# A change to a kernel

A Trainium2 kernel in raw Bass for eight cores. Each change is traced through the code before it is run; then its result is given, and at the end why.

## The inputs

From the reference program:

~~~python
D_MODEL = 1024
BATCH = 8
SEQ = 2048
DEPTH = 1
DEC_BATCH = 128
DEC_SEQ = 4
PAST_LEN = 16384
D_MIX = D_MODEL
D_CONV = D_MIX // 2
D_POOL = D_MIX - D_CONV
POOL_WINDOWS = (2, 4, 8, 16)
N_POOL_GROUPS = len(POOL_WINDOWS)
POOL_GC = D_POOL // N_POOL_GROUPS
POOL_MAX = max(POOL_WINDOWS)
CONV_W = 3
D_IN = 4 * D_CONV + 2 * D_POOL
EPS = 1e-6
def setup_inputs(seed: int = 0) -> dict:
    key = jax.random.key(seed)
    ks = jax.random.split(key, 12)
    f32 = jnp.float32
    x_prompt = jax.random.normal(ks[0], (BATCH, SEQ, D_MODEL), f32)
    x_sample = jax.random.normal(ks[1], (DEC_BATCH, DEC_SEQ, D_MODEL), f32)
    state_conv = jax.random.normal(ks[2], (DEPTH, DEC_BATCH, CONV_W - 1, D_CONV), f32)
    state_pool = jax.random.normal(ks[3], (DEPTH, DEC_BATCH, POOL_MAX - 1, D_POOL), f32)
    norm_g = 1.0 + 0.02 * jax.random.normal(ks[4], (DEPTH, D_MODEL), f32)
    w_in = jax.random.normal(ks[5], (DEPTH, D_MODEL, D_IN), f32) * D_MODEL ** -0.5
    conv_w = jax.random.normal(ks[6], (DEPTH, CONV_W, D_CONV), f32) * CONV_W ** -0.5
    pool_w = jax.random.normal(ks[7], (DEPTH, N_POOL_GROUPS, POOL_GC, POOL_GC), f32) * POOL_GC ** -0.5
    pool_scale = 1.0 + 0.02 * jax.random.normal(ks[8], (DEPTH, D_POOL), f32)
    w_out = jax.random.normal(ks[9], (DEPTH, D_MIX, D_MODEL), f32) * D_MIX ** -0.5
    final_g = 1.0 + 0.02 * jax.random.normal(ks[10], (D_MODEL,), f32)
    return {"x_prompt": x_prompt, "x_sample": x_sample,
            "state_conv": state_conv, "state_pool": state_pool,
            "norm_g": norm_g, "w_in": w_in, "conv_w": conv_w, "pool_w": pool_w,
            "pool_scale": pool_scale, "w_out": w_out, "final_g": final_g}
~~~

## The kernel

This version passes the check below. Parts that the changes do not touch are left out, as marked.

~~~python
import contextlib
import numpy as np
import concourse.bass as bass
import concourse.mybir as mybir
from concourse.bass_utils import run_bass_kernel_spmd
F32 = mybir.dt.float32
BF16 = mybir.dt.bfloat16
AF = mybir.ActivationFunctionType
ALU = mybir.AluOpType
N_CORES = 8
D = 1024
NKC = 8
SEQ = 2048
NS = 16
TPOS = 4
EPS = 1e-6
COL_B, COL_C, COL_U, COL_ZA, COL_V, COL_ZB = 0, 512, 1024, 1536, 2048, 2560
COLS = {"b": COL_B, "c": COL_C, "u": COL_U, "za": COL_ZA, "v": COL_V, "zb": COL_ZB}
WINDOWS = (2, 4, 8, 16)
GS_DOWN = (3, 2, 1, 0)
S = 4
NXS = 8
NH = 3
W_PIECES = [[(COL_V + 128 * g, 128)] for g in GS_DOWN] + [[(COL_ZB, 512)]] + [
# ... lines 25 to 38 left out
W_TABLE, W_RNG, W_TOT = _w_in_layout()
class Count:
    def __init__(self, sem, keys):
        self.sem = sem
        self.keys = list(keys)
        self.number = {k: i + 1 for i, k in enumerate(self.keys)}
        self.raised = 0
    def n(self, key):
        return self.number[key]
    def up(self, key):
        assert self.keys[self.raised] == key, (self.keys[self.raised], key)
        self.raised += 1
        return self.sem
class Steps:
    def __init__(self, sem):
        self.sem = sem
        self.n = 0
    def up(self):
        self.n += 1
        return self.sem
class Engine:
    def __init__(self, e):
        self.e = e
        self.seen = {}
    def wait_ge(self, sem, value):
        if self.seen.get(sem.name, 0) < value:
            self.seen[sem.name] = value
            self.e.wait_ge(sem, value)
def build_program():
    nc = bass.Bass("TRN2", target_bir_lowering=False)
    def din(name, shape):
        return nc.dram_tensor(name, list(shape), F32, kind="ExternalInput")
    def dout(name, shape):
        return nc.dram_tensor(name, list(shape), F32, kind="ExternalOutput")
    xp = din("xp", [SEQ, D]).ap()
    xs_d = din("xs", [NS * TPOS, D]).ap()
    sc_d = din("sc", [2 * NS, 512]).ap()
    sp_d = din("sp", [15 * NS, 512]).ap()
    ng_d = din("ng", [128, D]).ap()
    win_d = din("w_in", [128, W_TOT]).ap()
    cw_d = din("cw", [128, 12]).ap()
    pw_d = din("pw", [4, 128, 128]).ap().rearrange("g c d -> c g d")
    psc_d = din("psc", [128, 4]).ap()
    wout_d = din("w_out", [128, NKC * D]).ap()
    fg_d = din("fg", [128, D]).ap()
    yp = dout("yp", [SEQ, D]).ap()
    ys_d = dout("ys", [NS * TPOS, D]).ap()
    ncp_d = dout("ncp", [2, 512]).ap()
# ... lines 87 to 89 left out
    with contextlib.ExitStack() as es:
        def sb(name, shape, dt=F32):
            return es.enter_context(nc.sbuf_tensor(name, list(shape), dt))
        def ps(name, shape, dt=F32):
            return es.enter_context(nc.psum_tensor(name, list(shape), dt))
        def sem(name):
            return es.enter_context(nc.semaphore(name))
        w_in = sb("w_in_bf", [128, W_TOT], BF16)
        w_out = sb("w_out_bf", [128, 2, NKC, 512], BF16)
        pw = sb("pw_bf", [128, 4, 128], BF16)
        gb = sb("gb", [128, D])
        fgb = sb("fgb", [128, D])
        cw = sb("cw_sb", [128, 12])
        psc = sb("psc_sb", [128, 4])
        ident_bf = sb("ident_bf", [128, 128], BF16)
        ident_f = sb("ident_f", [128, 128])
        invcnt = sb("invcnt", [128, 16])
        neghalf = sb("neghalf", [128, 1])
        tmpfix = sb("tmpfix", [128, 16])
        xt = [sb(f"xt{i}", [128, D]) for i in range(NXS)]
        xt_s = sb("xt_s", [128, D])
        xsb = [sb(f"xsb{i}", [128, D], BF16) for i in range(2)]
        hT = [sb(f"hT{i}", [128, NKC, 512], BF16) for i in range(2)]
        hT_s = sb("hT_s", [128, NKC, 64], BF16)
        NSUB = 17
        ssx = sb("ssx", [128, NSUB])
        rx = sb("rx", [128, NSUB])
# ... lines 117 to 135 left out
        pT = ps("pT", [128, 1024], BF16)
        pP = [ps(f"pP{i}", [128, 512]) for i in range(4)]
        pW = ps("pW", [128, 512])
        pO = [ps("pO0", [128, 512]), ps("pO1", [128, 512])]
        pT3 = pT[:].rearrange("p (k t) -> p k t", k=NKC)
        pO0b3 = pO[0].bitcast(BF16)[:].rearrange("p (k t) -> p k t", k=NKC)
        def rows(gs):
            return 64 if gs == 16 else 128
        def xtile(gs):
            return xt_s if gs == 16 else xt[gs % NXS]
        def ntok(b):
            return 64 if b == S else 512
        def unit(b):
            return 16 if b == S else 1
        def hT_of(b):
            return hT_s if b == S else hT[b % 2]
        def mix_of(b):
            return mix_s if b == S else mix
        def pooled_of(b, g):
            return pooledS[g] if b == S else pooled[g]
        def cu(b, j, lo, hi):
            return cu_ext_s[:, j, lo:hi] if b == S else cu_ext[j][:, lo:hi]
        def vx(b, g, lo, hi):
            return v_ext_s[:, g, lo:hi] if b == S else v_ext[g][:, lo:hi]
        def v_new(b, g):
            return vx(b, g, 15 * unit(b), 15 * unit(b) + ntok(b))
        def cu_new(b, j):
            return cu(b, j, 2 * unit(b), 2 * unit(b) + ntok(b))
        def sbz_of(b, g):
            return sbz_s[:, g, :] if b == S else sbz[g][:, :]
        def sa_of(b, j):
            return sa_s[:, :] if b == S else sa[j % 2][:, :]
        def A_of(b, j):
            return Ab_s[:, :] if b == S else Ab[j % 2][:, :]
        GROUP = {0: (0, S), 1: (1,), 2: (2,), 3: (3,)}
        CHUNKS = []
# ... lines 172 to 176 left out
        PLACE = {c: i for i, c in enumerate(CHUNKS)}
        SUBS = [0, 1, 2, 3, 16] + list(range(4, 16))
        OUTS = [0, 1, 16, 2, 3] + list(range(4, 16))
        BG = [(x, g) for b in range(4) for x in GROUP[b] for g in GS_DOWN]
        BJ = [(x, j) for b in range(4) for j in range(4) for x in GROUP[b]]
        PB = [(b, g) for b in range(4) for g in GS_DOWN]
        PJ = [(b, j) for b in range(4) for j in range(4)]
        SQ = ["warm"] + [("x", gs) for gs in SUBS[:5]] + [("x", gs) for gs in range(4, 8)]
        SQ += [("h", gs) for gs in OUTS[:5]]
        SQ += [("x", gs) for gs in range(8, 12)] + [("h", gs) for gs in range(4, 8)]
        SQ += [("x", gs) for gs in range(12, 16)] + [("h", gs) for gs in range(8, 16)]
        pe_tr = Count(sem("pe_tr"), SUBS)
        pe_ch = Count(sem("pe_ch"), CHUNKS)
        pe_pw = Count(sem("pe_pw"), PB[:4] + [(S, "all")] + PB[4:])
        pe_out = Count(sem("pe_out"), [(gs, h) for gs in OUTS for h in range(2)])
        pe_st = Count(sem("pe_st"), [0, 1, 2, 3, 4, "cs", "vs0", "vs1", "vp", "cp"])
        a_sq = Count(sem("a_sq"), SQ)
        a_ev = Count(sem("a_ev"), [gs for gs in SUBS if gs not in (1, 3)])
        a_ch = Count(sem("a_ch"), [c for c in CHUNKS if c[1] in ("v", "zb", "u", "za")])
        a_t1 = Count(sem("a_t1"), BJ)
        a_st = Count(sem("a_st"), [0, 1, 2, 3, 4, "cs", "vs0", "vs1", "vp", "cp"])
        d_init = Count(sem("d_init"), ["halo"])
        d_xs = Count(sem("d_xs"), [0, 1, 2, 3, 16] + list(range(8, 16)))
        d_ev = Count(sem("d_ev"), [1, 3])
        d_ch = Count(sem("d_ch"), [c for c in CHUNKS if c[1] in ("c", "b")])
        d_pl = Count(sem("d_pl"), BG)
        d_vr = Count(sem("d_vr"), PB[:12])
# ... lines 204 to 206 left out
        d_th = Count(sem("d_th"), [(gs, h) for gs in OUTS for h in range(2)])
        d_ty = Count(sem("d_ty"), OUTS)
        d_own = Steps(sem("d_own"))
        p_id = Count(sem("p_id"), ["neghalf", "bf", "f"])
        p_rx = Count(sem("p_rx"), SUBS)
        p_xs = Count(sem("p_xs"), range(4, 8))
        p_sum = Count(sem("p_sum"), BG)
# ... lines 214 to 217 left out
        m_g = sem("m_g")
        m_const = sem("m_const")
# ... lines 220 to 222 left out
        m_w = [sem(f"m_w{k}") for k in range(len(W_PIECES))]
        m_wo = [sem(f"m_wo{h}") for h in range(2)]
        m_y = [sem(f"m_y{i}") for i in range(NH)]
        def evac(chunk):
            return a_ch if chunk[1] in ("v", "zb", "u", "za") else d_ch
        def x_landed(gs):
            return (m_xs, 16) if gs == 16 else (m_x[gs % NXS], 16 * (gs // NXS + 1))
        def hslot(gs):
            return OUTS.index(gs) % NH
        def stores_of_slot(gs):
            return OUTS.index(gs) // NH
        block = es.enter_context(nc.Block())
        @block.tensor
        def _(t):
            pe = Engine(t)
            def transposes(gs, q, alt=False):
                m = rows(gs)
                bank = pO0b3 if alt else pT3
                if gs in (4, 5, 6, 7):
                    pe.wait_ge(p_xs.sem, p_xs.n(gs))
                else:
                    pe.wait_ge(d_xs.sem, d_xs.n(gs))
                pe.wait_ge(p_id.sem, p_id.n("bf"))
                if alt and gs == 3:
                    pe.wait_ge(d_ev.sem, d_ev.n(1))
                if not alt and a_ev.n(gs) > 1:
                    pe.wait_ge(a_ev.sem, a_ev.n(gs) - 1)
                for kc in range(NKC):
                    ins = t.transpose(out=bank[:, kc, 0:m], in_=xsb[q][0:m, kc * 128:(kc + 1) * 128],
                                      identity=ident_bf[0:m, 0:m])
                ins.then_inc(pe_tr.up(gs), 1)
            def project(b, kind, i):
                c = (b, kind, i)
                place = PLACE[c]
                n = ntok(b)
                bank = pP[place % 4]
                if place >= 4:
                    was = CHUNKS[place - 4]
                    pe.wait_ge(evac(was).sem, evac(was).n(was))
                piece, off, width = W_TABLE[COLS[kind] + 128 * i]
                pe.wait_ge(m_w[piece], 16)
                if kind == "v":
                    for gs in ([16] if b == S else range(4 * b, 4 * b + 4)):
                        if gs in (1, 3):
                            pe.wait_ge(d_ev.sem, d_ev.n(gs))
                        else:
                            pe.wait_ge(a_ev.sem, a_ev.n(gs))
                for kc in range(NKC):
                    ins = t.matmul(bank[:, 0:n], lhsT=w_in[:, off + kc * width:off + kc * width + 128],
                                   rhs=hT_of(b)[:, kc, 0:n], start=(kc == 0), stop=(kc == NKC - 1))
                ins.then_inc(pe_ch.up(c), 1)
            def state_in(i):
                bank = pO[(i + 1) % 2]
                pe.wait_ge(m_stin, 48)
                pe.wait_ge(p_id.sem, p_id.n("f"))
                if i == 1:
                    pe.wait_ge(d_ev.sem, d_ev.n(3))
                if i >= 2:
                    pe.wait_ge(a_st.sem, a_st.n(i - 2))
                if i < 4:
                    t.transpose(out=bank[:, 0:128], in_=hsb[0][:, i * 128:(i + 1) * 128], identity=ident_f[:, :])
                    t.transpose(out=bank[:, 128:240], in_=hsb[0][0:112, 512 + i * 128:512 + (i + 1) * 128],
                                identity=ident_f[0:112, 0:112]).then_inc(pe_st.up(i), 1)
                else:
                    for j in range(4):
                        ins = t.transpose(out=bank[:, j * 32:(j + 1) * 32], in_=hsb[1][0:32, j * 128:(j + 1) * 128],
                                          identity=ident_f[0:32, 0:32])
                    ins.then_inc(pe_st.up(i), 1)
            def pool_map(b, g):
                pe.wait_ge(d_pl.sem, d_pl.n((b, g)))
                pe.wait_ge(m_pw, 16)
                if (b, g) != (0, 3):
                    before = (S, 0) if (b, g) == (1, 3) else PB[PB.index((b, g)) - 1]
                    pe.wait_ge(d_yb.sem, d_yb.n(before))
                t.matmul(pW[:, :], lhsT=pw[:, g, :], rhs=pooled[g][:, :], start=True,
                         stop=True).then_inc(pe_pw.up((b, g)), 1)
            def pool_map_sample():
                pe.wait_ge(d_pl.sem, d_pl.n((S, 0)))
                pe.wait_ge(d_yb.sem, d_yb.n((0, 0)))
                for g in GS_DOWN:
                    ins = t.matmul(pW[:, g * 64:(g + 1) * 64], lhsT=pw[:, g, :], rhs=pooledS[g][:, :], start=True,
                                   stop=True)
                ins.then_inc(pe_pw.up((S, "all")), 1)
# ... lines 306 to 330 left out
            def state_out_sample(part):
# ... lines 332 to 343 left out
                else:
                    pe.wait_ge(a_st.sem, a_st.n("cs"))
                    for g in range(4):
                        ins = t.transpose(out=pP[2][0:112, g * 128:(g + 1) * 128], in_=v_ext_s[:, g, 192:304],
                                          identity=ident_f[:, :])
                    ins.then_inc(pe_st.up("vs1"), 1)
            def state_out_prompt():
                for g in range(4):
                    ins = t.transpose(out=pP[0][0:15, g * 128:(g + 1) * 128], in_=v_ext[g][:, 512:527],
                                      identity=ident_f[:, :])
                ins.then_inc(pe_st.up("vp"), 1)
                for j in range(4):
                    ins = t.transpose(out=pP[1][0:2, j * 128:(j + 1) * 128], in_=cu_ext[j][:, 512:514],
                                      identity=ident_f[:, :])
                ins.then_inc(pe_st.up("cp"), 1)
            for gs in range(4):
                transposes(gs, gs % 2, alt=(gs % 2 == 1))
            for g in GS_DOWN:
                project(0, "v", g)
                if g == 3:
# ... lines 364 to 405 left out
        def _(t):
            act = Engine(t)
            def square(kind, gs):
                m = rows(gs)
                if kind == "x":
                    act.wait_ge(*x_landed(gs))
                else:
                    act.wait_ge(d_th.sem, d_th.n((gs, 1)))
                act.wait_ge(a_sq.sem, a_sq.n((kind, gs)) - 1)
                src = xtile(gs) if kind == "x" else hsb[hslot(gs)]
                dst = ssx if kind == "x" else ssh
                t.activation(out=junk[0:m, :], in_=src[0:m, :], func=AF.Square,
                             accum_out=dst[0:m, gs:gs + 1]).then_inc(a_sq.up((kind, gs)), 1)
            def evacuate(gs):
                m = rows(gs)
                act.wait_ge(pe_tr.sem, pe_tr.n(gs))
                c0 = 0 if gs == 16 else (gs % 4) * 128
                dst = hT_of(S if gs == 16 else gs // 4)
                t.activation(out=dst[:, :, c0:c0 + m], in_=pT3[:, :, 0:m],
                             func=AF.Copy).then_inc(a_ev.up(gs), 1)
            def bank_of(c):
                return pP[PLACE[c] % 4][:, 0:ntok(c[0])]
            def take_v(b, g):
                c = (b, "v", g)
                act.wait_ge(pe_ch.sem, pe_ch.n(c))
                if b == 0:
                    act.wait_ge(d_init.sem, d_init.n("halo"))
                elif b != S:
                    act.wait_ge(d_vr.sem, d_vr.n((b - 1, g)))
                t.activation(out=v_new(b, g), in_=bank_of(c), func=AF.Copy).then_inc(a_ch.up(c), 1)
            def take_zb(b, g):
                c = (b, "zb", g)
                act.wait_ge(pe_ch.sem, pe_ch.n(c))
                if b not in (0, S):
                    act.wait_ge(d_yb.sem, d_yb.n((b - 1, g)))
                t.activation(out=sbz_of(b, g), in_=bank_of(c), func=AF.Silu).then_inc(a_ch.up(c), 1)
            def take_u(b, j):
                c = (b, "u", j)
                act.wait_ge(pe_ch.sem, pe_ch.n(c))
                if b == 0:
                    act.wait_ge(d_init.sem, d_init.n("halo"))
                elif b != S:
                    act.wait_ge(d_cr.sem, d_cr.n((b - 1, j)))
                t.activation(out=cu_new(b, j), in_=bank_of(c), func=AF.Copy).then_inc(a_ch.up(c), 1)
            def sa_A_free(b, j):
                if b == S:
                    return (S, j - 1) if j > 0 else None
                if j >= 2:
                    return (b, j - 2)
                return (b - 1, j + 2) if b > 0 else None
            def take_za(b, j):
                c = (b, "za", j)
                act.wait_ge(pe_ch.sem, pe_ch.n(c))
                if sa_A_free(b, j):
                    act.wait_ge(d_ya.sem, d_ya.n(sa_A_free(b, j)))
                t.activation(out=sa_of(b, j), in_=bank_of(c), func=AF.Silu).then_inc(a_ch.up(c), 1)
            def first_tap(b, j):
                act.wait_ge(d_ch.sem, d_ch.n((b, "c", j)))
                act.wait_ge(m_const, 48)
                if b == S:
                    act.wait_ge(a_st.sem, a_st.n(4))
                if sa_A_free(b, j):
                    act.wait_ge(d_ya.sem, d_ya.n(sa_A_free(b, j)))
                t.activation(out=A_of(b, j), in_=cu(b, j, 0, ntok(b)), func=AF.Copy,
                             scale=cw[:, 3 * j:3 * j + 1]).then_inc(a_t1.up((b, j)), 1)
            def state_in(i):
                bank = pO[(i + 1) % 2]
                act.wait_ge(pe_st.sem, pe_st.n(i))
                if i < 4:
                    t.activation(out=v_ext_s[:, i, 0:240], in_=bank[:, 0:240],
                                 func=AF.Copy).then_inc(a_st.up(i), 1)
                else:
                    t.activation(out=cu_ext_s[:, :, 0:32], in_=bank[:, 0:128].rearrange("p (j c) -> p j c", j=4),
                                 func=AF.Copy).then_inc(a_st.up(i), 1)
            def state_out(key, dst, src, gs):
                act.wait_ge(pe_st.sem, pe_st.n(key))
                act.wait_ge(d_th.sem, d_th.n((gs, 1)))
                t.activation(out=dst, in_=src, func=AF.Copy).then_inc(a_st.up(key), 1)
            act.wait_ge(p_id.sem, p_id.n("neghalf"))
            t.activation(out=junk[:, 0:1], in_=neghalf[:, 0:1], func=AF.Silu).then_inc(a_sq.up("warm"), 1)
            for gs in SUBS[:5]:
                square("x", gs)
            evacuate(0)
            evacuate(2)
            for g in GS_DOWN:
                take_v(0, g)
                if g == 3:
# ... lines 493 to 542 left out
        def _(t):
            dve = Engine(t)
            def normalise(gs, q):
                m = rows(gs)
                dve.wait_ge(p_rx.sem, p_rx.n(gs))
                dve.wait_ge(m_g, 16)
                if gs in (2, 3):
                    dve.wait_ge(pe_tr.sem, pe_tr.n(gs - 2))
                elif gs == 16:
                    dve.wait_ge(pe_tr.sem, pe_tr.n(2))
                elif gs >= 8:
                    dve.wait_ge(pe_tr.sem, pe_tr.n(gs - 2))
                t.scalar_tensor_tensor(out=xsb[q][0:m, :], in0=xtile(gs)[0:m, :], scalar=rx[0:m, gs:gs + 1],
                                       in1=gb[0:m, :], op0=ALU.mult, op1=ALU.mult).then_inc(d_xs.up(gs), 1)
            def evacuate(gs):
                dve.wait_ge(pe_tr.sem, pe_tr.n(gs))
                t.tensor_copy(out=hT[0][:, :, gs * 128:(gs + 1) * 128],
                              in_=pO0b3[:, :, :]).then_inc(d_ev.up(gs), 1)
            def pool_diff(b, g):
                w = WINDOWS[g]
                u = unit(b)
                dve.wait_ge(p_sum.sem, p_sum.n((b, g)))
                first = t.scalar_tensor_tensor(
                    out=pooled_of(b, g)[:, :], in0=wsb[w][:, 15 * u:15 * u + ntok(b)], scalar=1.0 / w,
                    in1=v_new(b, g), op0=ALU.mult, op1=ALU.subtract)
                if b != 0:
                    first.then_inc(d_pl.up((b, g)), 1)
                else:
                    first.then_inc(d_own.up(), 1)
                    dve.wait_ge(d_own.sem, d_own.n)
                    n = w - 1
                    t.tensor_tensor(out=tmpfix[:, 0:n], in0=wsb[w][:, 15:15 + n], in1=invcnt[:, 0:n],
                                    op=ALU.mult).then_inc(d_own.up(), 1)
                    dve.wait_ge(d_own.sem, d_own.n)
                    t.tensor_tensor(out=pooled[g][:, 0:n], in0=tmpfix[:, 0:n], in1=v_ext[g][:, 15:15 + n],
                                    op=ALU.subtract).then_inc(d_pl.up((b, g)), 1)
                if b < 3:
                    dve.wait_ge(d_pl.sem, d_pl.n((b, g)))
                    t.tensor_copy(out=v_ext[g][:, 0:15], in_=v_ext[g][:, 512:527]).then_inc(d_vr.up((b, g)), 1)
            def pool_out(b, g, bank, key):
                dve.wait_ge(pe_pw.sem, pe_pw.n(key))
                dve.wait_ge(a_ch.sem, a_ch.n((b, "zb", g)))
                dve.wait_ge(m_const, 48)
                t.scalar_tensor_tensor(out=mix_of(b)[:, 4 + g, :], in0=bank, scalar=psc[:, g:g + 1],
                                       in1=sbz_of(b, g), op0=ALU.mult, op1=ALU.mult).then_inc(d_yb.up((b, g)), 1)
            def bank_of(c):
                return pP[PLACE[c] % 4][:, 0:ntok(c[0])]
            def times_c(b, j):
                c = (b, "c", j)
                dve.wait_ge(pe_ch.sem, pe_ch.n(c))
                dve.wait_ge(a_ch.sem, a_ch.n((b, "u", j)))
                t.tensor_tensor(out=cu_new(b, j), in0=bank_of(c), in1=cu_new(b, j),
                                op=ALU.mult).then_inc(d_ch.up(c), 1)
            def conv(b, j):
                c = (b, "b", j)
                u = unit(b)
                n = ntok(b)
                A = A_of(b, j)
# ... lines 601 to 618 left out
            def residual(gs):
                m = rows(gs)
                k = hslot(gs)
                for h in range(2):
# ... lines 623 to 625 left out
                    elif gs == 1:
                        dve.wait_ge(a_st.sem, a_st.n(4))
                    elif gs == 16:
                        dve.wait_ge(p_xs.sem, p_xs.n(7))
                    else:
                        dve.wait_ge(m_y[k], 16 * stores_of_slot(gs))
                    t.tensor_tensor(out=hsb[k][0:m, h * 512:(h + 1) * 512], in0=pO[h][0:m, :],
                                    in1=xtile(gs)[0:m, h * 512:(h + 1) * 512],
                                    op=ALU.add).then_inc(d_th.up((gs, h)), 1)
            def out_norm(gs):
                m = rows(gs)
                k = hslot(gs)
                dve.wait_ge(p_rh.sem, p_rh.n(gs))
                dve.wait_ge(a_sq.sem, a_sq.n(("h", gs)))
                t.scalar_tensor_tensor(out=hsb[k][0:m, :], in0=hsb[k][0:m, :], scalar=rh[0:m, gs:gs + 1],
                                       in1=fgb[0:m, :], op0=ALU.mult, op1=ALU.mult).then_inc(d_ty.up(gs), 1)
            for g in range(4):
                t.memset(v_ext[g][:, 0:15], 0.0)
                t.memset(cu_ext[g][:, 0:2], 0.0)
            for i in range(16):
                ins = t.memset(invcnt[:, i:i + 1], 1.0 / (i + 1))
            ins.then_inc(d_init.up("halo"), 1)
            normalise(0, 0)
            normalise(1, 1)
            evacuate(1)
            normalise(2, 0)
            normalise(3, 1)
            evacuate(3)
            normalise(16, 0)
            for g in GS_DOWN:
                pool_diff(0, g)
# ... lines 657 to 696 left out
        def _(t):
            pool = Engine(t)
            def w_piece(k):
                lo, hi = W_RNG[k]
                t.dma_start(out=w_in[:, lo:hi], in_=win_d[:, lo:hi]).then_inc(m_w[k], 16)
            def w_out_half(h):
                t.dma_start(out=w_out[:, h, :, :].rearrange("p k c -> p (k c)"),
                            in_=wout_d[:, h * NKC * 512:(h + 1) * NKC * 512]).then_inc(m_wo[h], 16)
            def rstd(kind, gs):
                m = rows(gs)
                src, dst, done = (ssx, rx, p_rx) if kind == "x" else (ssh, rh, p_rh)
                pool.wait_ge(a_sq.sem, a_sq.n((kind, gs)))
                t.tensor_scalar(out=dst[0:m, gs:gs + 1], in0=src[0:m, gs:gs + 1], scalar1=1.0 / D, scalar2=EPS,
                                op0=ALU.mult, op1=ALU.add).then_inc(p_own.up(), 1)
                pool.wait_ge(p_own.sem, p_own.n)
                t.tensor_tensor(out=dst[0:m, gs:gs + 1], in0=dst[0:m, gs:gs + 1], in1=neghalf[0:m, :],
                                op=ALU.pow).then_inc(done.up(gs), 1)
            def normalise(gs, q):
                for h in range(2):
                    cs = slice(h * 512, (h + 1) * 512)
                    pool.wait_ge(p_rx.sem, p_rx.n(gs))
                    t.tensor_scalar(out=hsb[2][:, cs], in0=xtile(gs)[:, cs], scalar1=rx[:, gs:gs + 1], scalar2=1.0,
                                    op0=ALU.mult, op1=ALU.mult).then_inc(p_own.up(), 1)
                    pool.wait_ge(p_own.sem, p_own.n)
                    pool.wait_ge(m_g, 16)
                    pool.wait_ge(pe_tr.sem, pe_tr.n(16 if gs == 4 else 3 if gs == 5 else gs - 2))
                    ins = t.tensor_tensor(out=xsb[q][:, cs], in0=hsb[2][:, cs], in1=gb[:, cs], op=ALU.mult)
                    ins.then_inc(p_xs.up(gs) if h == 1 else p_own.up(), 1)
            def window_sums(b, g):
                w = WINDOWS[g]
                u = unit(b)
                need = {w: 15}
                ww = w
                while ww > 2:
                    need[ww // 2] = need[ww] - ww // 2
                    ww //= 2
                hi = 15 * u + ntok(b)
                pool.wait_ge(a_ch.sem, a_ch.n((b, "v", g)))
                if b == S:
                    pool.wait_ge(a_st.sem, a_st.n(3 - 0))
                for ww in sorted(need):
                    lo = need[ww] * u
                    sh = ww // 2
                    last = BG.index((b, g))
                    used = [k for k in BG[:last] if WINDOWS[k[1]] == ww]
                    if used:
                        pool.wait_ge(d_pl.sem, d_pl.n(used[-1]))
                    if p_own.n:
                        pool.wait_ge(p_own.sem, p_own.n)
                    if last:
                        pool.wait_ge(p_sum.sem, last)
                    if ww == 2:
                        in0, in1 = vx(b, g, lo, hi), vx(b, g, lo - u, hi - u)
                    else:
                        in0, in1 = wsb[sh][:, lo:hi], wsb[sh][:, lo - sh * u:hi - sh * u]
                    ins = t.tensor_tensor(out=wsb[ww][:, lo:hi], in0=in0, in1=in1, op=ALU.add)
                    ins.then_inc(p_sum.up((b, g)) if ww == w else p_own.up(), 1)
            t.memset(ident_bf[:], 0.0).then_inc(p_own.up(), 1)
            t.memset(ident_f[:], 0.0).then_inc(p_own.up(), 1)
            t.memset(neghalf[:], -0.5).then_inc(p_id.up("neghalf"), 1)
            pool.wait_ge(p_own.sem, 2)
            t.affine_select(out=ident_bf[:], in_=ident_bf[:], compare_op=ALU.not_equal, fill=1.0, base=0,
                            pattern=[[-1, 128]], channel_multiplier=1).then_inc(p_id.up("bf"), 1)
            t.affine_select(out=ident_f[:], in_=ident_f[:], compare_op=ALU.not_equal, fill=1.0, base=0,
                            pattern=[[-1, 128]], channel_multiplier=1).then_inc(p_id.up("f"), 1)
            pool.wait_ge(p_id.sem, p_id.n("neghalf"))
            rstd("x", 0)
            rstd("x", 1)
            pool.wait_ge(*x_landed(2))
            w_piece(0)
            rstd("x", 2)
            rstd("x", 3)
            for k in range(1, 4):
                w_piece(k)
            t.dma_start(out=pw[:], in_=pw_d).then_inc(m_pw, 16)
            rstd("x", 16)
            w_piece(4)
            w_piece(5)
            for g in GS_DOWN:
                window_sums(0, g)
                if g > 0:
                    w_piece(9 - g)
            w_out_half(0)
            w_out_half(1)
            for g in GS_DOWN:
# ... lines 782 to 803 left out
        def _(t):
            sp = Engine(t)
            def load_x(gs):
                if gs == 16:
                    t.dma_start(out=xt_s[0:64, :], in_=xs_d[:, :]).then_inc(m_xs, 16)
                    return
                if gs >= NXS:
                    sp.wait_ge(d_th.sem, d_th.n((gs - NXS, 1)))
                t.dma_start(out=xt[gs % NXS][:, :], in_=xp[gs * 128:(gs + 1) * 128, :]).then_inc(m_x[gs % NXS], 16)
            def store_y(gs):
                m = rows(gs)
                k = hslot(gs)
                sp.wait_ge(d_ty.sem, d_ty.n(gs))
                dst = ys_d[:, :] if gs == 16 else yp[gs * 128:(gs + 1) * 128, :]
                t.dma_start(out=dst, in_=hsb[k][0:m, :]).then_inc(m_y[k], 16)
            def store_state(key, dst, src):
                sp.wait_ge(a_st.sem, a_st.n(key))
                t.dma_start(out=dst, in_=src).then_inc(m_stout, 16)
            load_x(0)
            t.dma_start(out=gb[:], in_=ng_d).then_inc(m_g, 16)
            for gs in (1, 2, 3, 16):
                load_x(gs)
            t.dma_start(out=cw[:], in_=cw_d).then_inc(m_const, 16)
            t.dma_start(out=psc[:], in_=psc_d).then_inc(m_const, 16)
            t.dma_start(out=hsb[0][:, 0:512], in_=sp_d[0:128, :]).then_inc(m_stin, 16)
            t.dma_start(out=hsb[0][0:112, 512:1024], in_=sp_d[128:240, :]).then_inc(m_stin, 16)
            t.dma_start(out=hsb[1][0:32, 0:512], in_=sc_d[:, :]).then_inc(m_stin, 16)
            t.dma_start(out=fgb[:], in_=fg_d).then_inc(m_const, 16)
            sp.wait_ge(m_w[4], 16)
            load_x(4)
            load_x(5)
            sp.wait_ge(m_w[5], 16)
            load_x(6)
            load_x(7)
            for gs in OUTS[:13]:
                store_y(gs)
                if gs + NXS < 16:
                    load_x(gs + NXS)
                if gs == 11:
                    store_state("cs", ncs_d, xt[2][0:32, 0:512])
                    store_state("vs0", nps_d[0:128, :], xt[3][:, 0:512])
            store_y(12)
            store_state("vs1", nps_d[128:240, :], xt[2][0:112, 512:1024])
            store_y(13)
            store_y(14)
            store_state("vp", npp_d, xt[1][0:15, 0:512])
            store_state("cp", ncp_d, xt[1][0:2, 512:1024])
            store_y(15)
            sp.wait_ge(m_stout, 16 * 5)
            for k in range(NH):
                sp.wait_ge(m_y[k], 16 * len([gs for gs in OUTS if hslot(gs) == k]))
            t.nop()
    return nc
_NC_CACHE = {}
def _piece_major(w, pieces):
    outs = []
    for subs in pieces:
        for (c0, n) in subs:
            outs.append(w[:, c0:c0 + n].reshape(NKC, 128, n).transpose(1, 0, 2).reshape(128, NKC * n))
    return np.ascontiguousarray(np.concatenate(outs, axis=1))
def kernel(x_prompt, x_sample, state_conv, state_pool, norm_g, w_in, conv_w, pool_w, pool_scale, w_out, final_g):
    f = np.float32
    x_prompt = np.asarray(x_prompt, f); x_sample = np.asarray(x_sample, f)
    state_conv = np.asarray(state_conv, f); state_pool = np.asarray(state_pool, f)
    w_in2 = _piece_major(np.asarray(w_in, f)[0], W_PIECES)
    w_out2 = _piece_major(np.asarray(w_out, f)[0], [[(0, 512)], [(512, 512)]])
    ng = np.ascontiguousarray(np.broadcast_to(np.asarray(norm_g, f)[0].reshape(1, D), (128, D)))
    fg = np.ascontiguousarray(np.broadcast_to(np.asarray(final_g, f).reshape(1, D), (128, D)))
    cw = np.ascontiguousarray(np.asarray(conv_w, f)[0].T.reshape(4, 128, 3).transpose(1, 0, 2).reshape(128, 12))
    psc = np.ascontiguousarray(np.asarray(pool_scale, f)[0].reshape(4, 128).T)
    pw = np.ascontiguousarray(np.asarray(pool_w, f)[0])
# ... lines 875 to 878 left out
    for c in range(N_CORES):
        sl = slice(NS * c, NS * (c + 1))
        in_maps.append({
            "xp": np.ascontiguousarray(x_prompt[c]),
            "xs": np.ascontiguousarray(x_sample[sl].transpose(1, 0, 2).reshape(NS * TPOS, D)),
            "sc": np.ascontiguousarray(state_conv[0, sl].transpose(1, 0, 2).reshape(2 * NS, 512)),
            "sp": np.ascontiguousarray(state_pool[0, sl].transpose(1, 0, 2).reshape(15 * NS, 512)),
            "ng": ng, "w_in": w_in2, "cw": cw, "pw": pw, "psc": psc, "w_out": w_out2, "fg": fg,
        })
    res = run_bass_kernel_spmd(nc, in_maps, core_ids=list(range(N_CORES)))
    R = res.results
# ... lines 890 to 898 left out
~~~

## The check

Each version is built for the chip and then run in the instruction-level simulator with its race detector on. The run must end, and the outputs must be finite and agree with the reference within bounds. A version can fail by a data race, a semaphore race, a deadlock, NaN or inf, wrong values, a read of memory that it has not written, or a refusal by the build. The simulator fills memory that was never written with NaN and refuses most reads of bytes that still belong to an earlier tile.

## Change 1, to the kernel above

~~~diff
--- before.py
+++ after.py
@@ -74,13 +74,12 @@
     xs_d = din("xs", [NS * TPOS, D]).ap()
     sc_d = din("sc", [2 * NS, 512]).ap()
     sp_d = din("sp", [15 * NS, 512]).ap()
-    ng_d = din("ng", [128, D]).ap()
+    gains_d = din("gains", [1, 2 * D]).ap()
     win_d = din("w_in", [128, W_TOT]).ap()
     cw_d = din("cw", [128, 12]).ap()
     pw_d = din("pw", [4, 128, 128]).ap().rearrange("g c d -> c g d")
     psc_d = din("psc", [128, 4]).ap()
     wout_d = din("w_out", [128, NKC * D]).ap()
-    fg_d = din("fg", [128, D]).ap()
     yp = dout("yp", [SEQ, D]).ap()
     ys_d = dout("ys", [NS * TPOS, D]).ap()
     ncp_d = dout("ncp", [2, 512]).ap()
@@ -105,6 +104,7 @@
         ident_f = sb("ident_f", [128, 128])
         invcnt = sb("invcnt", [128, 16])
         neghalf = sb("neghalf", [128, 1])
+        ones = sb("ones_row", [1, 128])
         tmpfix = sb("tmpfix", [128, 16])
         xt = [sb(f"xt{i}", [128, D]) for i in range(NXS)]
         xt_s = sb("xt_s", [128, D])
@@ -138,7 +138,10 @@
         pW = ps("pW", [128, 512])
         pO = [ps("pO0", [128, 512]), ps("pO1", [128, 512])]
         pT3 = pT[:].rearrange("p (k t) -> p k t", k=NKC)
-        pO0b3 = pO[0].bitcast(BF16)[:].rearrange("p (k t) -> p k t", k=NKC)
+        first_banks = [[pT[:, 0:512], pO[0].bitcast(BF16)[:, 0:512]],
+                       [pW.bitcast(BF16)[:, 0:512], pO[1].bitcast(BF16)[:, 0:512]]]
+        def first_bank(gs, h):
+            return first_banks[gs % 2][h].rearrange("p (k t) -> p k t", k=4)
         def rows(gs):
             return 64 if gs == 16 else 128
         def xtile(gs):
@@ -177,6 +180,7 @@
         PLACE = {c: i for i, c in enumerate(CHUNKS)}
         SUBS = [0, 1, 2, 3, 16] + list(range(4, 16))
         OUTS = [0, 1, 16, 2, 3] + list(range(4, 16))
+        HALVES = [(gs, h) for gs in range(4) for h in range(2)] + [16] + list(range(4, 16))
         BG = [(x, g) for b in range(4) for x in GROUP[b] for g in GS_DOWN]
         BJ = [(x, j) for b in range(4) for j in range(4) for x in GROUP[b]]
         PB = [(b, g) for b in range(4) for g in GS_DOWN]
@@ -185,19 +189,22 @@
         SQ += [("h", gs) for gs in OUTS[:5]]
         SQ += [("x", gs) for gs in range(8, 12)] + [("h", gs) for gs in range(4, 8)]
         SQ += [("x", gs) for gs in range(12, 16)] + [("h", gs) for gs in range(8, 16)]
-        pe_tr = Count(sem("pe_tr"), SUBS)
+        pe_g = Count(sem("pe_g"), range(4))
+        pe_tr = Count(sem("pe_tr"), HALVES)
         pe_ch = Count(sem("pe_ch"), CHUNKS)
         pe_pw = Count(sem("pe_pw"), PB[:4] + [(S, "all")] + PB[4:])
         pe_out = Count(sem("pe_out"), [(gs, h) for gs in OUTS for h in range(2)])
         pe_st = Count(sem("pe_st"), [0, 1, 2, 3, 4, "cs", "vs0", "vs1", "vp", "cp"])
         a_sq = Count(sem("a_sq"), SQ)
-        a_ev = Count(sem("a_ev"), [gs for gs in SUBS if gs not in (1, 3)])
+        a_g = Count(sem("a_g"), [2, 3])
+        a_ev = Count(sem("a_ev"), SUBS)
         a_ch = Count(sem("a_ch"), [c for c in CHUNKS if c[1] in ("v", "zb", "u", "za")])
         a_t1 = Count(sem("a_t1"), BJ)
         a_st = Count(sem("a_st"), [0, 1, 2, 3, 4, "cs", "vs0", "vs1", "vp", "cp"])
         d_init = Count(sem("d_init"), ["halo"])
-        d_xs = Count(sem("d_xs"), [0, 1, 2, 3, 16] + list(range(8, 16)))
-        d_ev = Count(sem("d_ev"), [1, 3])
+        d_g = Count(sem("d_g"), [0, 1])
+        d_xs = Count(sem("d_xs"), [k for k in HALVES if k not in range(4, 8)])
+        d_ev = Count(sem("d_ev"), range(4))
         d_ch = Count(sem("d_ch"), [c for c in CHUNKS if c[1] in ("c", "b")])
         d_pl = Count(sem("d_pl"), BG)
         d_vr = Count(sem("d_vr"), PB[:12])
@@ -207,7 +214,7 @@
         d_th = Count(sem("d_th"), [(gs, h) for gs in OUTS for h in range(2)])
         d_ty = Count(sem("d_ty"), OUTS)
         d_own = Steps(sem("d_own"))
-        p_id = Count(sem("p_id"), ["neghalf", "bf", "f"])
+        p_id = Count(sem("p_id"), ["neghalf", "ones", "bf", "f"])
         p_rx = Count(sem("p_rx"), SUBS)
         p_xs = Count(sem("p_xs"), range(4, 8))
         p_sum = Count(sem("p_sum"), BG)
@@ -235,20 +242,34 @@
         @block.tensor
         def _(t):
             pe = Engine(t)
-            def transposes(gs, q, alt=False):
+            def spread_gains():
+                pe.wait_ge(m_g, 32)
+                pe.wait_ge(p_id.sem, p_id.n("ones"))
+                for i in range(4):
+                    t.matmul(pP[i][:, :], lhsT=ones[:, :], rhs=xt[4 + i // 2][0:1, (i % 2) * 512:(i % 2 + 1) * 512], start=True,
+                             stop=True).then_inc(pe_g.up(i), 1)
+            def first_transposes(gs):
+                pe.wait_ge(p_id.sem, p_id.n("bf"))
+                if gs >= 2:
+                    pe.wait_ge(a_ev.sem, a_ev.n(gs - 2))
+                    pe.wait_ge(d_ev.sem, d_ev.n(gs - 2))
+                for h in range(2):
+                    pe.wait_ge(d_xs.sem, d_xs.n((gs, h)))
+                    for kc in range(4 * h, 4 * h + 4):
+                        ins = t.transpose(out=first_bank(gs, h)[:, kc - 4 * h, :], in_=xsb[gs % 2][:, kc * 128:(kc + 1) * 128],
+                                          identity=ident_bf[:, :])
+                    ins.then_inc(pe_tr.up((gs, h)), 1)
+            def transposes(gs, q):
                 m = rows(gs)
-                bank = pO0b3 if alt else pT3
                 if gs in (4, 5, 6, 7):
                     pe.wait_ge(p_xs.sem, p_xs.n(gs))
                 else:
                     pe.wait_ge(d_xs.sem, d_xs.n(gs))
-                pe.wait_ge(p_id.sem, p_id.n("bf"))
-                if alt and gs == 3:
-                    pe.wait_ge(d_ev.sem, d_ev.n(1))
-                if not alt and a_ev.n(gs) > 1:
-                    pe.wait_ge(a_ev.sem, a_ev.n(gs) - 1)
+                if gs == 16:
+                    pe.wait_ge(d_ev.sem, d_ev.n(2))
+                pe.wait_ge(a_ev.sem, a_ev.n(gs) - 1)
                 for kc in range(NKC):
-                    ins = t.transpose(out=bank[:, kc, 0:m], in_=xsb[q][0:m, kc * 128:(kc + 1) * 128],
+                    ins = t.transpose(out=pT3[:, kc, 0:m], in_=xsb[q][0:m, kc * 128:(kc + 1) * 128],
                                       identity=ident_bf[0:m, 0:m])
                 ins.then_inc(pe_tr.up(gs), 1)
             def project(b, kind, i):
@@ -259,14 +280,16 @@
                 if place >= 4:
                     was = CHUNKS[place - 4]
                     pe.wait_ge(evac(was).sem, evac(was).n(was))
+                else:
+                    pe.wait_ge(d_g.sem, d_g.n(1))
+                    pe.wait_ge(a_g.sem, a_g.n(3))
                 piece, off, width = W_TABLE[COLS[kind] + 128 * i]
                 pe.wait_ge(m_w[piece], 16)
                 if kind == "v":
                     for gs in ([16] if b == S else range(4 * b, 4 * b + 4)):
-                        if gs in (1, 3):
+                        pe.wait_ge(a_ev.sem, a_ev.n(gs))
+                        if gs < 4:
                             pe.wait_ge(d_ev.sem, d_ev.n(gs))
-                        else:
-                            pe.wait_ge(a_ev.sem, a_ev.n(gs))
                 for kc in range(NKC):
                     ins = t.matmul(bank[:, 0:n], lhsT=w_in[:, off + kc * width:off + kc * width + 128],
                                    rhs=hT_of(b)[:, kc, 0:n], start=(kc == 0), stop=(kc == NKC - 1))
@@ -275,7 +298,7 @@
                 bank = pO[(i + 1) % 2]
                 pe.wait_ge(m_stin, 48)
                 pe.wait_ge(p_id.sem, p_id.n("f"))
-                if i == 1:
+                if i == 0:
                     pe.wait_ge(d_ev.sem, d_ev.n(3))
                 if i >= 2:
                     pe.wait_ge(a_st.sem, a_st.n(i - 2))
@@ -356,8 +379,9 @@
                     ins = t.transpose(out=pP[1][0:2, j * 128:(j + 1) * 128], in_=cu_ext[j][:, 512:514],
                                       identity=ident_f[:, :])
                 ins.then_inc(pe_st.up("cp"), 1)
+            spread_gains()
             for gs in range(4):
-                transposes(gs, gs % 2, alt=(gs % 2 == 1))
+                first_transposes(gs)
             for g in GS_DOWN:
                 project(0, "v", g)
                 if g == 3:
@@ -416,6 +440,10 @@
                 dst = ssx if kind == "x" else ssh
                 t.activation(out=junk[0:m, :], in_=src[0:m, :], func=AF.Square,
                              accum_out=dst[0:m, gs:gs + 1]).then_inc(a_sq.up((kind, gs)), 1)
+            def first_evacuate(gs):
+                act.wait_ge(pe_tr.sem, pe_tr.n((gs, 0)))
+                t.activation(out=hT[0][:, 0:4, gs * 128:(gs + 1) * 128], in_=first_bank(gs, 0),
+                             func=AF.Copy).then_inc(a_ev.up(gs), 1)
             def evacuate(gs):
                 m = rows(gs)
                 act.wait_ge(pe_tr.sem, pe_tr.n(gs))
@@ -461,7 +489,7 @@
                 t.activation(out=sa_of(b, j), in_=bank_of(c), func=AF.Silu).then_inc(a_ch.up(c), 1)
             def first_tap(b, j):
                 act.wait_ge(d_ch.sem, d_ch.n((b, "c", j)))
-                act.wait_ge(m_const, 48)
+                act.wait_ge(m_const, 32)
                 if b == S:
                     act.wait_ge(a_st.sem, a_st.n(4))
                 if sa_A_free(b, j):
@@ -483,10 +511,19 @@
                 t.activation(out=dst, in_=src, func=AF.Copy).then_inc(a_st.up(key), 1)
             act.wait_ge(p_id.sem, p_id.n("neghalf"))
             t.activation(out=junk[:, 0:1], in_=neghalf[:, 0:1], func=AF.Silu).then_inc(a_sq.up("warm"), 1)
-            for gs in SUBS[:5]:
-                square("x", gs)
-            evacuate(0)
-            evacuate(2)
+            for i in (2, 3):
+                act.wait_ge(pe_g.sem, pe_g.n(i))
+                t.activation(out=fgb[:, (i - 2) * 512:(i - 1) * 512], in_=pP[i][:, :],
+                             func=AF.Copy).then_inc(a_g.up(i), 1)
+            square("x", 0)
+            square("x", 1)
+            first_evacuate(0)
+            square("x", 2)
+            first_evacuate(1)
+            square("x", 3)
+            first_evacuate(2)
+            first_evacuate(3)
+            square("x", 16)
             for g in GS_DOWN:
                 take_v(0, g)
                 if g == 3:
@@ -545,19 +582,26 @@
             def normalise(gs, q):
                 m = rows(gs)
                 dve.wait_ge(p_rx.sem, p_rx.n(gs))
-                dve.wait_ge(m_g, 16)
-                if gs in (2, 3):
-                    dve.wait_ge(pe_tr.sem, pe_tr.n(gs - 2))
-                elif gs == 16:
-                    dve.wait_ge(pe_tr.sem, pe_tr.n(2))
+                if gs == 16:
+                    dve.wait_ge(pe_tr.sem, pe_tr.n((2, 1)))
                 elif gs >= 8:
                     dve.wait_ge(pe_tr.sem, pe_tr.n(gs - 2))
                 t.scalar_tensor_tensor(out=xsb[q][0:m, :], in0=xtile(gs)[0:m, :], scalar=rx[0:m, gs:gs + 1],
                                        in1=gb[0:m, :], op0=ALU.mult, op1=ALU.mult).then_inc(d_xs.up(gs), 1)
-            def evacuate(gs):
-                dve.wait_ge(pe_tr.sem, pe_tr.n(gs))
-                t.tensor_copy(out=hT[0][:, :, gs * 128:(gs + 1) * 128],
-                              in_=pO0b3[:, :, :]).then_inc(d_ev.up(gs), 1)
+            def first_normalise(gs):
+                dve.wait_ge(p_rx.sem, p_rx.n(gs))
+                dve.wait_ge(d_g.sem, d_g.n(1))
+                if gs >= 2:
+                    dve.wait_ge(pe_tr.sem, pe_tr.n((gs - 2, 1)))
+                for h in range(2):
+                    cs = slice(h * 512, (h + 1) * 512)
+                    t.scalar_tensor_tensor(out=xsb[gs % 2][:, cs], in0=xt[gs][:, cs], scalar=rx[:, gs:gs + 1],
+                                           in1=gb[:, cs], op0=ALU.mult,
+                                           op1=ALU.mult).then_inc(d_xs.up((gs, h)), 1)
+            def first_evacuate(gs):
+                dve.wait_ge(pe_tr.sem, pe_tr.n((gs, 1)))
+                t.tensor_copy(out=hT[0][:, 4:8, gs * 128:(gs + 1) * 128],
+                              in_=first_bank(gs, 1)).then_inc(d_ev.up(gs), 1)
             def pool_diff(b, g):
                 w = WINDOWS[g]
                 u = unit(b)
@@ -582,7 +626,7 @@
             def pool_out(b, g, bank, key):
                 dve.wait_ge(pe_pw.sem, pe_pw.n(key))
                 dve.wait_ge(a_ch.sem, a_ch.n((b, "zb", g)))
-                dve.wait_ge(m_const, 48)
+                dve.wait_ge(m_const, 32)
                 t.scalar_tensor_tensor(out=mix_of(b)[:, 4 + g, :], in0=bank, scalar=psc[:, g:g + 1],
                                        in1=sbz_of(b, g), op0=ALU.mult, op1=ALU.mult).then_inc(d_yb.up((b, g)), 1)
             def bank_of(c):
@@ -636,6 +680,7 @@
                 m = rows(gs)
                 k = hslot(gs)
                 dve.wait_ge(p_rh.sem, p_rh.n(gs))
+                dve.wait_ge(a_g.sem, a_g.n(3))
                 dve.wait_ge(a_sq.sem, a_sq.n(("h", gs)))
                 t.scalar_tensor_tensor(out=hsb[k][0:m, :], in0=hsb[k][0:m, :], scalar=rh[0:m, gs:gs + 1],
                                        in1=fgb[0:m, :], op0=ALU.mult, op1=ALU.mult).then_inc(d_ty.up(gs), 1)
@@ -645,12 +690,12 @@
             for i in range(16):
                 ins = t.memset(invcnt[:, i:i + 1], 1.0 / (i + 1))
             ins.then_inc(d_init.up("halo"), 1)
-            normalise(0, 0)
-            normalise(1, 1)
-            evacuate(1)
-            normalise(2, 0)
-            normalise(3, 1)
-            evacuate(3)
+            for i in range(2):
+                dve.wait_ge(pe_g.sem, pe_g.n(i))
+                t.tensor_copy(out=gb[:, i * 512:(i + 1) * 512], in_=pP[i][:, :]).then_inc(d_g.up(i), 1)
+            for gs in range(4):
+                first_normalise(gs)
+                first_evacuate(gs)
             normalise(16, 0)
             for g in GS_DOWN:
                 pool_diff(0, g)
@@ -718,8 +763,8 @@
                     t.tensor_scalar(out=hsb[2][:, cs], in0=xtile(gs)[:, cs], scalar1=rx[:, gs:gs + 1], scalar2=1.0,
                                     op0=ALU.mult, op1=ALU.mult).then_inc(p_own.up(), 1)
                     pool.wait_ge(p_own.sem, p_own.n)
-                    pool.wait_ge(m_g, 16)
-                    pool.wait_ge(pe_tr.sem, pe_tr.n(16 if gs == 4 else 3 if gs == 5 else gs - 2))
+                    pool.wait_ge(d_g.sem, d_g.n(1))
+                    pool.wait_ge(pe_tr.sem, pe_tr.n((3, 1) if gs == 4 else 16 if gs == 5 else gs - 2))
                     ins = t.tensor_tensor(out=xsb[q][:, cs], in0=hsb[2][:, cs], in1=gb[:, cs], op=ALU.mult)
                     ins.then_inc(p_xs.up(gs) if h == 1 else p_own.up(), 1)
             def window_sums(b, g):
@@ -751,9 +796,10 @@
                         in0, in1 = wsb[sh][:, lo:hi], wsb[sh][:, lo - sh * u:hi - sh * u]
                     ins = t.tensor_tensor(out=wsb[ww][:, lo:hi], in0=in0, in1=in1, op=ALU.add)
                     ins.then_inc(p_sum.up((b, g)) if ww == w else p_own.up(), 1)
+            t.memset(neghalf[:], -0.5).then_inc(p_id.up("neghalf"), 1)
+            t.memset(ones[:], 1.0).then_inc(p_id.up("ones"), 1)
             t.memset(ident_bf[:], 0.0).then_inc(p_own.up(), 1)
             t.memset(ident_f[:], 0.0).then_inc(p_own.up(), 1)
-            t.memset(neghalf[:], -0.5).then_inc(p_id.up("neghalf"), 1)
             pool.wait_ge(p_own.sem, 2)
             t.affine_select(out=ident_bf[:], in_=ident_bf[:], compare_op=ALU.not_equal, fill=1.0, base=0,
                             pattern=[[-1, 128]], channel_multiplier=1).then_inc(p_id.up("bf"), 1)
@@ -762,20 +808,21 @@
             pool.wait_ge(p_id.sem, p_id.n("neghalf"))
             rstd("x", 0)
             rstd("x", 1)
-            pool.wait_ge(*x_landed(2))
             w_piece(0)
             rstd("x", 2)
+            w_piece(1)
             rstd("x", 3)
-            for k in range(1, 4):
-                w_piece(k)
+            w_piece(2)
+            w_piece(3)
+            w_piece(4)
             t.dma_start(out=pw[:], in_=pw_d).then_inc(m_pw, 16)
+            w_piece(5)
+            w_piece(6)
             rstd("x", 16)
-            w_piece(4)
-            w_piece(5)
+            w_piece(7)
+            w_piece(8)
             for g in GS_DOWN:
                 window_sums(0, g)
-                if g > 0:
-                    w_piece(9 - g)
             w_out_half(0)
             w_out_half(1)
             for g in GS_DOWN:
@@ -819,20 +866,20 @@
             def store_state(key, dst, src):
                 sp.wait_ge(a_st.sem, a_st.n(key))
                 t.dma_start(out=dst, in_=src).then_inc(m_stout, 16)
-            load_x(0)
-            t.dma_start(out=gb[:], in_=ng_d).then_inc(m_g, 16)
-            for gs in (1, 2, 3, 16):
+            for i in range(2):
+                t.dma_start(out=xt[4 + i][0:1, :], in_=gains_d[:, i * D:(i + 1) * D]).then_inc(m_g, 16)
+            for gs in (0, 1, 2, 3, 16):
                 load_x(gs)
             t.dma_start(out=cw[:], in_=cw_d).then_inc(m_const, 16)
             t.dma_start(out=psc[:], in_=psc_d).then_inc(m_const, 16)
             t.dma_start(out=hsb[0][:, 0:512], in_=sp_d[0:128, :]).then_inc(m_stin, 16)
             t.dma_start(out=hsb[0][0:112, 512:1024], in_=sp_d[128:240, :]).then_inc(m_stin, 16)
             t.dma_start(out=hsb[1][0:32, 0:512], in_=sc_d[:, :]).then_inc(m_stin, 16)
-            t.dma_start(out=fgb[:], in_=fg_d).then_inc(m_const, 16)
-            sp.wait_ge(m_w[4], 16)
+            sp.wait_ge(m_w[5], 16)
+            sp.wait_ge(pe_g.sem, pe_g.n(3))
             load_x(4)
             load_x(5)
-            sp.wait_ge(m_w[5], 16)
+            sp.wait_ge(m_w[6], 16)
             load_x(6)
             load_x(7)
             for gs in OUTS[:13]:
@@ -867,8 +914,7 @@
     state_conv = np.asarray(state_conv, f); state_pool = np.asarray(state_pool, f)
     w_in2 = _piece_major(np.asarray(w_in, f)[0], W_PIECES)
     w_out2 = _piece_major(np.asarray(w_out, f)[0], [[(0, 512)], [(512, 512)]])
-    ng = np.ascontiguousarray(np.broadcast_to(np.asarray(norm_g, f)[0].reshape(1, D), (128, D)))
-    fg = np.ascontiguousarray(np.broadcast_to(np.asarray(final_g, f).reshape(1, D), (128, D)))
+    gains = np.ascontiguousarray(np.concatenate([np.asarray(norm_g, f)[0], np.asarray(final_g, f)]).reshape(1, 2 * D))
     cw = np.ascontiguousarray(np.asarray(conv_w, f)[0].T.reshape(4, 128, 3).transpose(1, 0, 2).reshape(128, 12))
     psc = np.ascontiguousarray(np.asarray(pool_scale, f)[0].reshape(4, 128).T)
     pw = np.ascontiguousarray(np.asarray(pool_w, f)[0])
@@ -883,7 +929,7 @@
             "xs": np.ascontiguousarray(x_sample[sl].transpose(1, 0, 2).reshape(NS * TPOS, D)),
             "sc": np.ascontiguousarray(state_conv[0, sl].transpose(1, 0, 2).reshape(2 * NS, 512)),
             "sp": np.ascontiguousarray(state_pool[0, sl].transpose(1, 0, 2).reshape(15 * NS, 512)),
-            "ng": ng, "w_in": w_in2, "cw": cw, "pw": pw, "psc": psc, "w_out": w_out2, "fg": fg,
+            "gains": gains, "w_in": w_in2, "cw": cw, "pw": pw, "psc": psc, "w_out": w_out2,
         })
     res = run_bass_kernel_spmd(nc, in_maps, core_ids=list(range(N_CORES)))
     R = res.results
~~~

### Trace

1. The hunks, in order.
 - Inputs: `ng` and `fg` go, `gains` [1, 2048] comes. `ones` [1,128] is added in SBUF.
 - `first_banks` replaces `pO0b3`: pT/pO0 for even gs, pW/pO1 for odd gs.
 - `HALVES`, `pe_g`, `a_g` and `d_g` are new. `pe_tr`, `a_ev`, `d_xs`, `d_ev` and `p_id` get new keys.
 - PE: `spread_gains`, `first_transposes`, a leaner `transposes`, and altered waits in `project` and `state_in`.
 - ACT: fgb copies and interleaved `first_evacuate`. `m_const` drops to 32.
 - DVE: gb copies, `first_normalise`, `first_evacuate`, and an `a_g` wait in `out_norm`.
 - Pool: memset order, wait keys in `normalise`, and earlier weight DMAs.
 - SP: gain rows go into xt4/xt5; the waits before `load_x(4)` and `load_x(6)` change.
 - Host: arrays only.

2. Gains data. SP issues two DMAs, xt[4] row 0 from columns 0..1023 and xt[5] row 0 from columns 1024..2047, both raising `m_g`. PE waits for 32, the full sum of both, so no partial count can meet it. The loop gives i=0: xt[4] 0:512, i=1: xt[4] 512:1024, i=2 and 3: xt[5]. The host concatenates norm_g then final_g, so pP0/pP1 hold the norm gain and pP2/pP3 the final gain. K=1, M=128, N=512 in fp32 fills exactly one 2 KiB bank, with `start=True`. Multiplying by 1.0 over a single contraction row spreads the gain, and the operands are both F32 from SBUF.

3. Who writes `ones`? Pool memsets neghalf (`p_id` 1), then `ones` (`p_id` 2). PE waits `p_id.n("ones")` = 2. Could the count 1 come from `ones` before neghalf is whole? The Trainium skill's GPSIMD page says completion needs all eight cores, idle ones included, and each core is FIFO, so `ones` cannot complete first. The affine_selects raise 3 and 4, matching the key order.

4. Is xt[4] overwritten before PE reads it? `sp.wait_ge(pe_g.sem, pe_g.n(3))` is a wait for 4 completed matmuls and precedes `load_x(4)` and `load_x(5)`. `m_x[4]` was not raised by the gain DMA, so `x_landed(4)` still means 16 from the real load. Ordered.

5. Readers of pP0..3. DVE waits pe_g 1 and 2 and copies into gb (d_g 1, 2). ACT waits 3 and 4 and copies into fgb (a_g 1, 2). Projects at places 0..3 wait d_g 2 and a_g 2, so PE cannot overwrite or collide. Places from 4 on follow an evacuation of the earlier projection. gb readers: `first_normalise` waits d_g 2, later DVE `normalise` calls inherit it, and Pool `normalise` waits it. The fgb reader `out_norm` waits a_g 2.

6. First trips through the transposes. For gs=0, DVE writes xsb0 columns 0:512 (d_xs 1) and 512:1024 (d_xs 2). PE writes pT (pe_tr 1), then pO0 (pe_tr 2). ACT reads pT after 1 and DVE reads pO0 after 2. For gs=1, pW (pe_tr 3) and pO1 (pe_tr 4). For gs=2, PE waits a_ev 1 and d_ev 1 before touching pT/pO0, and DVE waits pe_tr 2 before rewriting xsb0. For gs=3, a_ev 2, d_ev 2 and pe_tr 4 do the same. No bank has two engines in it at once. Four 128-column bf16 transposes make even, contiguous runs in 1 KiB, which agrees with the PSUM page on paired 2-byte writes.

7. Keys. `HALVES` numbers (0,0)..(3,1) as 1..8, 16 as 9, 4 as 10. Tuples are not in `range(4, 8)`, so d_xs keeps all eight halves. ACT raises a_ev 0,1,2,3 in SUBS order; a_sq runs warm, x0, x1, x2, x3, x16, also in order.

8. Does the new interleave form a cycle? ACT: fgb copies, squares 0 and 1, evacuate 0. Evacuate 0 needs d_xs 1, which needs p_rx for 0 and d_g, both reachable. Square 2 follows; Pool's `rstd` 2 waits only for that. DVE alternates normalise gs and evacuate gs, and evacuate 1 needs pe_tr 4, which needs only its own d_xs. Evacuate 3 on ACT needs p_rx 3, from square 3 earlier. Square 16 comes last; Pool issues pieces up to 6 before `rstd` 16, so SP's waits on m_w[5] and m_w[6] depend on nothing later. No circle appears.

9. Reuse of the banks afterwards. `transposes(16)` takes all of pT after a_ev 4. `state_in(0)` takes pO1 and now waits d_ev 4, which also covers pO0 for `state_in(1)`. `pool_map(0,3)` takes pW with no d_yb wait; earlier on PE, `project(0,"v",3)` waited a_ev 4, so ACT's last pW read is finished. `project` for v also waits d_ev for all four tiles, so both halves of hT[0] are there.

10. xsb reuse in Pool `normalise`. Formerly gs=4 waited for 16 and gs=5 for 3; now gs=4 waits (3,1)=8 and gs=5 waits 9. If gs=4 uses xsb0, can it overwrite what transposes of 16 still read? The calls and the q values are left out. The printed order has Pool run `window_sums(0, g)` for g=3..0 first, waiting a_ch of (0,"v",0). ACT raised that after PE finished `project(0,"v",0)`, and PE matmuls complete in program order. The `if g == 3:` body sits before that project; if transposes of 16 stand there, they are complete. A Pool sum for S, next in BG, would also need 16 evacuated. If gs=4 uses xsb1, (3,1) is exactly the needed wait. The printed lines do not show a race, though this stays the softest point.

11. `m_const`: three DMAs became two, 32 in all; `first_tap` and `pool_out` wait 32. conv is left out, and whether it holds a wait of its own on m_const cannot be seen. residual and project_out are also partly left out; no printed line contradicts them.

12. Weight DMAs: pieces 0..8 are each issued once, with PE waiting 16 on each one's own semaphore. The removed `x_landed(2)` wait on Pool guarded no data that w_piece touches, and `rstd` still waits a_sq. `ones` adds 512 bytes per partition, small growth.

13. Weighing: values, counts and bank handovers all close in printed code. The riskiest new access is the gain rows parked in xt[4]/xt[5], closed by `sp.wait_ge(pe_g.sem, pe_g.n(3))`; the remaining doubt is the gs=4/gs=5 wait swap and the unseen lines. The forecast is a pass.

Verdict before the run: it passes the check (chance of passing: 80 in 100).

### Result

The version passed the check. It also gave the right result on a Trainium2 chip.

## Why change 1 passed

A near version failed with a data race:

~~~text
PsumBankConflict: PSUM bank conflict (core 0): Activation READ(pT) and the earlier PE WRITE(pT) both use PSUM bank 0, partitions 0-31, and nothing orders them: the earlier instruction is PE instruction #12 and engine Activation is only synchronized with PE instructions through #8.
Prior Instruction I-62 :  PE Matmult out=[dt.bfloat16@pT_set+896:[[1024, 128], [1, 128]]] in=[dt.bfloat16@ident_bf_set:[[128, 128], [1, 128]], dt.bfloat16@xsb0_set+896:[[1024, 128], [1, 128]]] start_tensor_calc=True stop_tensor_calc=True is_transpose=True tile_size=(128, 128) tile_position=(0, 0)  update:S[pe_tr]++1
[cut]
~~~

From that version to this one (the hunks that bear on the fault; one other is left out):

~~~diff
--- before.py
+++ after.py
@@ -139,5 +139,8 @@
         pO = [ps("pO0", [128, 512]), ps("pO1", [128, 512])]
         pT3 = pT[:].rearrange("p (k t) -> p k t", k=NKC)
-        pO0b3 = pO[0].bitcast(BF16)[:].rearrange("p (k t) -> p k t", k=NKC)
+        first_banks = [[pT[:, 0:512], pO[0].bitcast(BF16)[:, 0:512]],
+                       [pW.bitcast(BF16)[:, 0:512], pO[1].bitcast(BF16)[:, 0:512]]]
+        def first_bank(gs, h):
+            return first_banks[gs % 2][h].rearrange("p (k t) -> p k t", k=4)
         def rows(gs):
             return 64 if gs == 16 else 128
@@ -247,5 +250,4 @@
                              stop=True).then_inc(pe_g.up(i), 1)
             def first_transposes(gs):
-                bank = pO0b3 if gs % 2 else pT3
                 pe.wait_ge(p_id.sem, p_id.n("bf"))
                 if gs >= 2:
@@ -255,5 +257,5 @@
                     pe.wait_ge(d_xs.sem, d_xs.n((gs, h)))
                     for kc in range(4 * h, 4 * h + 4):
-                        ins = t.transpose(out=bank[:, kc, :], in_=xsb[gs % 2][:, kc * 128:(kc + 1) * 128],
+                        ins = t.transpose(out=first_bank(gs, h)[:, kc - 4 * h, :], in_=xsb[gs % 2][:, kc * 128:(kc + 1) * 128],
                                           identity=ident_bf[:, :])
                     ins.then_inc(pe_tr.up((gs, h)), 1)
@@ -442,5 +443,5 @@
             def first_evacuate(gs):
                 act.wait_ge(pe_tr.sem, pe_tr.n((gs, 0)))
-                t.activation(out=hT[0][:, 0:4, gs * 128:(gs + 1) * 128], in_=(pO0b3 if gs % 2 else pT3)[:, 0:4, :],
+                t.activation(out=hT[0][:, 0:4, gs * 128:(gs + 1) * 128], in_=first_bank(gs, 0),
                              func=AF.Copy).then_inc(a_ev.up(gs), 1)
             def evacuate(gs):
@@ -601,5 +602,5 @@
                 dve.wait_ge(pe_tr.sem, pe_tr.n((gs, 1)))
                 t.tensor_copy(out=hT[0][:, 4:8, gs * 128:(gs + 1) * 128],
-                              in_=(pO0b3 if gs % 2 else pT3)[:, 4:8, :]).then_inc(d_ev.up(gs), 1)
+                              in_=first_bank(gs, 1)).then_inc(d_ev.up(gs), 1)
             def pool_diff(b, g):
                 w = WINDOWS[g]
~~~

The change splits each of the first four tiles' transposes into two halves that are evacuated by two engines, so the sharpest risk is one PSUM bank used by PE and a reader at once. What keeps it right is `first_banks = [[pT[:, 0:512], pO[0].bitcast(BF16)[:, 0:512]],` and its second row: each half has its own bank (pT, pO0, pW, pO1).

ACT waits only for `pe_tr.n((gs, 0))`, while PE goes straight on to half 1. In the near version both halves of a tile lay in one bank (`bank = pO0b3 if gs % 2 else pT3`, columns `kc`). There ACT's read of pT after half 0 met PE's write at `pT_set+896`. That offset is 7 × 128, so kc = 7, the last transpose of half 1. The message knows ACT synchronized only through PE #8. Four gain matmuls and four transposes of half 0 make eight, and #12 ends half 1.

The rule is in the PSUM skill page and the message: two engines may not use one bank and quadrant at once, even at different columns. Here half 1 goes to pO0 or pO1, and reuse two tiles later waits for `a_ev.n(gs - 2)` and `d_ev.n(gs - 2)`.

The trace in hindsight. The forecast was right. Step 6 decided it: it gave each half its bank and followed the reuse at gs=2 and gs=3. It closes exactly the fault of the near version.

Step 9 closes the later uses of pO1, pO0 and pW; it is sound on the printed waits. Its "takes all of pT" is loose: `rows(16)` is 64, so `transposes(16)` writes 64 of each 128 columns, in the same bank.

Step 8 is false in "Square 2 follows; Pool's `rstd` 2 waits only for that": `rstd` also waits on `p_own` for its own first operation. No cycle follows from it.

Step 10 rested on left-out calls and q values, and step 11 on the left-out body of conv; the pass settles both doubts for the simulator, and the chip run gave the right result. Step 11 also calls a `project_out` partly left out, but no printed line contains that name.

To carry over. When a tile's transposes are split so that one engine reads the first half while PE writes the second, check that the halves lie in different PSUM banks, since disjoint columns of one bank still collide, and that each bank's reuse waits for its own reader.
